# A change to a kernel

A Trainium2 kernel in raw Bass. Each change is traced through the code before it is run; then its result is given, and at the end why.

## The inputs

From the reference program:

~~~python
D_MODEL = 1024
BATCH = 1
SEQ = 1024
DEPTH = 1
CHUNK = 64
LEFT_CHUNKS = 8
BAND = LEFT_CHUNKS + 1
CONV_WIDTH = D_MODEL // 2
CONV_GROUP = 64
CONV_GROUPS = CONV_WIDTH // CONV_GROUP
CONV_K = 3
HEAD_DIM = 64
N_HEADS = (D_MODEL - CONV_WIDTH) // HEAD_DIM
ATTN_WIDTH = N_HEADS * HEAD_DIM
MIX_WIDTH = CONV_WIDTH + ATTN_WIDTH
IN_COLS = 3 * CONV_WIDTH + 3 * ATTN_WIDTH
REL_CLIP = 128
REL_TABLE = (CHUNK - 1) + REL_CLIP + 1
D_FF = 4 * D_MODEL
EPS = 1e-6
NEG_INF = -1e30
kernel_name = "hybrid_conv_chunkattn_block"
_drawn_inputs = setup_inputs
def setup_inputs(seed: int = 0) -> dict:
    key = jax.random.key(seed)
    ks = jax.random.split(key, 16)
    f32 = jnp.float32
    nrm = lambda k, shp, sc: jax.random.normal(k, shp, f32) * sc
    gain = lambda k, shp: 1.0 + 0.01 * jax.random.normal(k, shp, f32)
    return {
        "x": jax.random.normal(ks[0], (BATCH, SEQ, D_MODEL), f32),
        "norm_mix_g": gain(ks[1], (DEPTH, D_MODEL)),
        "w_in": nrm(ks[2], (DEPTH, D_MODEL, IN_COLS), D_MODEL ** -0.5),
        "conv_w": nrm(ks[3], (DEPTH, CONV_K, CONV_WIDTH), CONV_K ** -0.5),
        "conv_b": nrm(ks[4], (DEPTH, CONV_WIDTH), 0.01),
        "q_norm_g": gain(ks[5], (DEPTH, HEAD_DIM)),
        "k_norm_g": gain(ks[6], (DEPTH, HEAD_DIM)),
        "rel_bias": nrm(ks[7], (DEPTH, N_HEADS, REL_TABLE), 0.1),
        "conv_out_g": gain(ks[8], (DEPTH, CONV_WIDTH)),
        "attn_out_g": gain(ks[9], (DEPTH, ATTN_WIDTH)),
        "w_out": nrm(ks[10], (DEPTH, MIX_WIDTH, D_MODEL), MIX_WIDTH ** -0.5),
        "norm_mlp_g": gain(ks[11], (DEPTH, D_MODEL)),
        "w_mlp_in": nrm(ks[12], (DEPTH, D_MODEL, D_FF), D_MODEL ** -0.5),
        "w_mlp_out": nrm(ks[13], (DEPTH, D_FF, D_MODEL), D_FF ** -0.5),
    }
def setup_inputs(seed=0):
    import zlib
    import numpy as np
    out = dict(_drawn_inputs(seed))
    spreads = {}
    factors = {'norm_mix_g': 3.826,
     'conv_b': 64.0,
     'q_norm_g': 8.0,
     'k_norm_g': 8.0,
     'conv_out_g': 58.037,
     'attn_out_g': 56.689,
     'norm_mlp_g': 36.648,
     'rel_bias': 5.814}
    for name, (base, spread) in spreads.items():
        noise = np.random.default_rng([zlib.crc32(name.encode()), seed]).standard_normal(out[name].shape)
        drawn = base * np.exp(spread * noise) if base else spread * noise
        out[name] = __import__('jax').numpy.asarray(drawn.astype(out[name].dtype))
    for name, factor in factors.items():
        out[name] = (out[name] * factor).astype(out[name].dtype)
    return out
~~~

## The kernel

This version passes the check below. Parts that the changes do not touch are left out, as marked.

~~~python
import concourse.bass as bass
from concourse import mybir
from contextlib import ExitStack
F32 = mybir.dt.float32
F32R = mybir.dt.float32r
ALU = mybir.AluOpType
ACT = mybir.ActivationFunctionType
AX = mybir.AxisListType
P = 128
SEQ = 1024
DM = 1024
FF = 4 * DM
CHUNK = 64
LEFT = 8
CW = DM // 2
HD = 64
NHEAD = CW // HD
NTAB = 192
CLIP = 128
EPS = 1e-6
NEG = -1e30
NT = SEQ // P
KD = DM // P
HALF = 512
NH2 = SEQ // HALF
NPAIR = CW // P
PAIR = P // HD
MAXB = LEFT * CHUNK // P + 1
BANDW = MAXB * P
UNITS = NT * PAIR
FT = 4
NFB = FF // (FT * P)
REVW = BANDW + P - 1
VARY = BANDW - 2 * P
SKEW = REVW - VARY
PASSES = ((0, 0), (0, 1), (1, 0))
HI, LO = 0, 1
CBASE = {"q": 3 * CW, "k": 4 * CW, "v": 5 * CW, "C": CW, "H": 2 * CW, "B": 0}
ORDER = ("q", "k", "v", "C", "H", "B")
NW = len(ORDER)
NSLOT = 3
def build(nc, x, norm_mix_g, w_in, conv_w, conv_b, q_norm_g, k_norm_g, rel_bias,
          conv_out_g, attn_out_g, w_out, norm_mlp_g, w_mlp_in, w_mlp_out, out):
    ctx = ExitStack()
    with ctx:
        BASE = 16512
        KB = 1024
        RA, RB, RC, RD, RE = (BASE + KB * o for o in (0, 64, 96, 128, 192))
        def plan(at):
            cur = [at]
            def put(name, shape, dt):
                size = 4
                for n in shape[1:]:
                    size *= n
                t = nc.alloc_sbuf_tensor_at(name, list(shape), dt, offset=cur[0])
                cur[0] += (size + 31) // 32 * 32
                return t
            return put, cur
        actT = nc.alloc_sbuf_tensor_at("actT", [P, 2, KD, SEQ], F32R, offset=RA)
        xin = nc.alloc_sbuf_tensor_at("xin", [P, NT, DM], F32, offset=RB)
        ymix = nc.alloc_sbuf_tensor_at("ymix", [P, NT, KD, P], F32, offset=RB)
        put, top = plan(RB)
        w1 = put("w1", [P, 2, 2, KD, P], F32R)
        relu = put("relu", [P, 2, HALF], F32)
        hsq = put("hsq", [P, 2, HALF], F32)
        assert top[0] <= RC
        h = nc.alloc_sbuf_tensor_at("h", [P, NT, DM], F32, offset=RC)
        put, top = plan(RC)
        qT = put("qT", [P, 2, SEQ], F32R)
        zs = put("zs", [P, 3, HALF], F32)
        sq = put("sq", [P, 3, HALF], F32)
        cs = put("cs", [P, HALF], F32)
        ub = put("ub", [P, HALF + 2], F32)
        on = put("on", [P, 2, HALF], F32)
        osq_at = top[0]
        osq = put("osq", [P, HALF], F32)
        assert top[0] <= RD
        vT = nc.alloc_sbuf_tensor_at("vT", [P, HALF], F32, offset=osq_at)
        wo = nc.alloc_sbuf_tensor_at("wo", [P, KD, 2, DM], F32R, offset=RD)
        hid = nc.alloc_sbuf_tensor_at("hid", [P, 2, FT, SEQ], F32R, offset=RD)
        w2 = nc.alloc_sbuf_tensor_at("w2", [P, 2, FT, DM], F32R, offset=RD + 32 * KB)
        put, top = plan(RD)
        wsl = put("wsl", [P, NSLOT, 2, KD, P], F32R)
        WO_EARLY = NSLOT
        kT = put("kT", [P, 2, SEQ], F32R)
        V = put("V", [P, NT, PAIR, 2, HD], F32R)
        bias = put("bias", [P, PAIR, BANDW], F32)
        prob = put("prob", [P, 2, BANDW], F32)
        pT = put("pT", [P, 2, BANDW], F32R)
        sqh = put("sqh", [P, 2, HALF], F32R)
        sql = put("sql", [P, 2, HALF], F32R)
        uT = put("uT", [P, 2, P], F32)
        assert top[0] <= RE
        woraw = nc.alloc_sbuf_tensor_at("woraw", [P, 2 * KD, SEQ], F32, offset=RA)
        junk = nc.alloc_sbuf_tensor_at("junk", [P, DM], F32, offset=RD + 52 * KB)
        rb = nc.alloc_sbuf_tensor_at("rb", [NHEAD, NTAB], F32, offset=RD + 57 * KB)
        rev = nc.alloc_sbuf_tensor_at("rev", [NHEAD, REVW], F32, offset=RD + 58 * KB)
        put, top = plan(RE)
        raw = put("raw", [P, 2, KD * P], F32)
        gB = put("gB", [P, DM], F32)
        ident = put("ident", [P, P], F32)
        ones = put("ones", [P, P], F32R)
        prm_all = put("prm_all", [P, 6, NPAIR], F32)
        prm = put("prm", [P, 6], F32)
        gqk = put("gqk", [P, 2], F32)
        eps = put("eps", [P, 1], F32)
        ssx = put("ssx", [P, NT], F32)
        sdx = put("sdx", [P, NT], F32)
        rsx = put("rsx", [P, NT], F32)
        negm = put("negm", [P, UNITS], F32)
        esum = put("esum", [P, UNITS], F32)
        orl = put("orl", [P, 8], F32)
        oss = put("oss", [P, 8], F32)
        osd = put("osd", [P, 8], F32)
        ors = put("ors", [P, 8], F32)
        assert top[0] <= nc.sbuf_usable_end
        def col(t):
            c = (t + NT // 2) % NT * P
            return slice(c, c + P)
        W0, W1_, W2_, CB, CG, AG = range(6)
        PJ = ctx.enter_context(nc.psum_tensor("PJ", [P, 2, HALF], F32))
        SC = ctx.enter_context(nc.psum_tensor("SC", [P, 2 * HALF], F32))
        PT = ctx.enter_context(nc.psum_tensor("PT", [P, 2 * HALF], F32))
        OB = ctx.enter_context(nc.psum_tensor("OB", [P, HALF], F32))
        SS = ctx.enter_context(nc.psum_tensor("SS", [P, HALF], F32))
        UP, UQ = OB[:, 0:2 * P].rearrange("p (b c) -> p b c", b=2), OB[:, 2 * P:4 * P]
        MM2BANK = [SC[:, 0:HALF], SC[:, HALF:2 * HALF], PT[:, 0:HALF], PT[:, HALF:2 * HALF], OB[:, :], SS[:, :]]
        revd = nc.dram_tensor("revd", [NHEAD, REVW], F32, kind="Internal").ap()
        skewd = nc.dram_tensor("skewd", [NHEAD, P, SKEW], F32, kind="Internal").ap()
        names = """
        x_in g_in prm_in rel_in rev_out skew_out bias_in x_again g_again out_written
        consts act_warm passed mask_set masks_ok prm_g rev_built
        ssx_done sdx_done rsx_done xs_done tr_done xhi_done xlo_done junk_done
        whi_done w_ready proj_done ones_done vt_done sc_done pt_done pv_done us_done uq_done oq_done ot_done
        prm_ready halo_done sql_done rs_done zn_done rsc_done znc_done qklo_done vlo_done u_done t1_done t2_done t3_done y_done
        sm_done ptlo_done rl_done osc_done osq_done oss_done ors_done on_done
        zs_done sq_done sqh_done hi_done vcopy_done cs_done vhi_done exp_done pthi_done ss_read osd_done
        wohi_done wo_ready woq_ready ymhi_done ym_ready mix_done hadd_done
        mm1_done mm2_done relu_done hsq_done hhi_done hlo_done acc_done
        """.split()
        s = {n: ctx.enter_context(nc.semaphore(n)) for n in names}
        PRIMED = 3
        def wait_alone(eng, sem, value):
            eng.wait_ge(sem, value)
            eng.sem_inc(s["passed"], 1)
        x_in = [ctx.enter_context(nc.semaphore(f"x_in{i}")) for i in range(NT)]
        raw_in = [ctx.enter_context(nc.semaphore(f"raw_in{i}")) for i in range(2)]
        wor_in = [ctx.enter_context(nc.semaphore(f"wor_in{i}")) for i in range(KD)]
        xr_in = [ctx.enter_context(nc.semaphore(f"xr_in{i}")) for i in range(NT)]
        x_t = x[0].rearrange("(t p) d -> p t d", p=P)
        out_t = out[0].rearrange("(t p) d -> p t d", p=P)
        w_in_t = w_in[0].rearrange("(k p) c -> p k c", p=P)
        w1_t = w_mlp_in[0].rearrange("(k p) f -> p k f", p=P)
        raw_k = raw[:, :, :].rearrange("p r (k c) -> p r k c", c=P)
        N_B = NPAIR * NW
        POOL_WO = (0, 1, 2, 4, 6)
        VEC_WO = (3, 5, 7)
        RAW_B = N_B // 2
        G = 2 * NW
        D_ORDER = (("w1", 0), ("w1", 1), ("w2", 0), ("w2", 1), ("w1", 2), ("w2", 2), ("w1", 3), ("w2", 3))
        ND = len(D_ORDER)
        block = ctx.enter_context(nc.Block())
        @block.sync
        def _(sp):
            def load_in(it, w, more=0):
                cols = bass.ds(it * P + (CBASE[ORDER[w]] + more * P), P)
                sp.dma_start(raw_k[:, w % 2], w_in_t[:, :, cols]).then_inc(raw_in[w % 2], 16)
            for t in range(NT):
                sp.dma_start(xin[:, t, :], x_t[:, t, :]).then_inc(x_in[t], 16)
                if t == 0:
                    sp.dma_start(gB[:, :], bass.AP(norm_mix_g.tensor, 0, [[0, P], [1, DM]])).then_inc(s["g_in"], 16)
                if t in (1, 3):
                    load_in(0, t // 2)
            for i, g in enumerate((q_norm_g, k_norm_g)):
                for r in range(PAIR):
                    sp.dma_start(gqk[r * HD:(r + 1) * HD, i:i + 1], g.rearrange("o d -> d o"),
                                 allow_slow_non_contiguous=True).then_inc(s["prm_in"], 16)
            for j, g in ((W0, conv_w[0, 0]), (W1_, conv_w[0, 1]), (W2_, conv_w[0, 2]), (CB, conv_b[0]),
                         (CG, conv_out_g[0]), (AG, attn_out_g[0])):
                sp.dma_start(prm_all[:, j, :], g.rearrange("(i p) -> p i", p=P),
                             allow_slow_non_contiguous=True).then_inc(s["prm_in"], 16)
            sp.wait_ge(s["rev_built"], 3)
            sp.dma_start(revd, rev[:, :]).then_inc(s["rev_out"], 16)
            with sp.Fori(1, NPAIR) as nxt:
                for w in range(2, NW + 2):
                    sp.wait_ge(s["w_ready"], nxt * NW + (w - 1 - NW))
# ... lines 187 to 194 left out
            def load_mlp(b, j, more=0):
                kind, f = D_ORDER[j]
                f += more * FT
                if kind == "w1":
                    sp.dma_start(raw_k[:, j % 2], w1_t[:, :, bass.ds(b * (FT * P) + f * P, P)]).then_inc(raw_in[j % 2], 16)
                else:
                    sp.dma_start(raw[:, j % 2, :], w_mlp_out[0, bass.ds(b * (FT * P) + f * P, P), :]).then_inc(raw_in[j % 2], 16)
            for j in range(2):
                sp.wait_ge(s["w_ready"], N_B - 1 + j)
                load_mlp(0, j)
            for t in range(NT):
                if t == 0:
                    sp.wait_ge(s["sc_done"], NPAIR * UNITS)
                if t == 2:
                    sp.wait_ge(s["qklo_done"], NPAIR * 4)
                if t == 3:
                    sp.wait_ge(s["mix_done"], 1)
                sp.dma_start(h[:, t, :], x_t[:, t, :]).then_inc(xr_in[t], 16)
            sp.dma_start(gB[:, :], bass.AP(norm_mlp_g.tensor, 0, [[0, P], [1, DM]])).then_inc(s["g_again"], 16)
            with sp.Fori(2, NFB + 1) as nxt:
                for j in range(2, ND + 2):
                    sp.wait_ge(s["w_ready"], nxt * ND + (N_B + j - 1 - 2 * ND))
                    load_mlp(nxt, j % ND, -2 if j < ND else -1)
            for j in range(2, ND):
                sp.wait_ge(s["w_ready"], N_B + (NFB - 1) * ND + j - 1)
                load_mlp(NFB - 1, j)
            for t in range(NT):
                sp.wait_ge(s["acc_done"], (NFB - 1) * 2 * NT + 2 * (t + 1))
                sp.dma_start(out_t[:, t, :], h[:, t, :]).then_inc(s["out_written"], 16)
            sp.wait_ge(s["out_written"], 16 * NT)
        @block.gpsimd
        def _(pool):
            nc.gpsimd.memset(ident[:, :], 0.0).then_inc(s["consts"], 1)
            pool.wait_ge(s["consts"], 1)
            nc.gpsimd.affine_select(out=ident[:, :], in_=ident[:, :], compare_op=ALU.not_equal, fill=1.0, base=0,
                                    pattern=[[-1, P]], channel_multiplier=1).then_inc(s["consts"], 1)
            with pool.Fori(0, NPAIR) as it:
                for w in range(NW):
                    sl = w % NSLOT
                    pool.wait_ge(raw_in[w % 2], it * (NW // 2 * 16) + 16 * (w // 2 + 1))
                    wait_alone(pool, s["proj_done"], it * G + (PRIMED + (w + 1 if w >= NSLOT else w - 2)))
                    nc.gpsimd.tensor_copy(wsl[:, sl, HI], raw_k[:, w % 2]).then_inc(s["whi_done"], 1)
                    pool.wait_ge(s["whi_done"], it * NW + (w + 1))
                    nc.gpsimd.tensor_tensor(wsl[:, sl, LO], raw_k[:, w % 2], wsl[:, sl, HI].bitcast(F32),
                                            ALU.subtract).then_inc(s["w_ready"], 1)
            for k in POOL_WO:
                pool.wait_ge(s["wohi_done"], k + 1)
                nc.gpsimd.tensor_tensor(wo[:, k, LO, :].rearrange("p (a c) -> p a c", a=2), woraw[:, 2 * k:2 * k + 2, 0:HALF],
                                        wo[:, k, HI, :].rearrange("p (a c) -> p a c", a=2).bitcast(F32), ALU.subtract
                                        ).then_inc(s["woq_ready"], 1)
            pool.wait_ge(s["tr_done"], NT + NT // 2)
            with pool.Fori(0, NFB) as b:
                for j, (kind, f) in enumerate(D_ORDER):
                    pool.wait_ge(raw_in[j % 2], b * (ND // 2 * 16) + 16 * (RAW_B + j // 2 + 1))
                    if kind == "w1":
                        wait_alone(pool, s["mm1_done"], b * (2 * FT) + (PRIMED + 2 * f - 2))
                        hi, lo, src = w1[:, f % 2, HI], w1[:, f % 2, LO], raw_k[:, j % 2]
                    else:
                        wait_alone(pool, s["mm2_done"], b * (2 * NT) + 1)
                        hi, lo, src = w2[:, HI, f], w2[:, LO, f], raw[:, j % 2, :]
                    nc.gpsimd.tensor_copy(hi, src).then_inc(s["whi_done"], 1)
                    pool.wait_ge(s["whi_done"], b * ND + (N_B + j + 1))
                    nc.gpsimd.tensor_tensor(lo, src, hi.bitcast(F32), ALU.subtract).then_inc(s["w_ready"], 1)
        GROUPS = (("q", 0), ("k", 0), ("v", 0), ("q", 1), ("k", 1), ("v", 1),
                  ("C", 0), ("H", 0), ("B", 0), ("C", 1), ("H", 1), ("B", 1))
        QKGROUP = (0, 1, 3, 4)
        TURN = (-1, 0, 2, 3, 4, 6)
        OTURN = (5, 9)
        LAST_OTURN = 7
        NLEAD = 4
        REST = (G - NLEAD) * 3 * KD
        FILL = (15,) * 12 + (12,) * 4
        FILL_LAST = (14,) * 12 + (12, 12, 0, 0)
        def half(n):
            return slice(n * HALF, (n + 1) * HALF)
        def zbuf(n):
            return n % 2 if n < 4 else 2
        def keys(u):
            return min(u // 2 + 1, MAXB)
        def score_at(u):
            return P if keys(u) == MAXB else 0
        @block.scalar
        def _(act):
            act.sem_inc(s["ss_read"], 2)
            act.dma_start(rb[:, :], rel_bias[0]).then_inc(s["rel_in"], 16)
            act.wait_ge(s["masks_ok"], 3)
            act.activation(osd[:, 0:1], eps[:, 0:1], ACT.Sqrt).then_inc(s["act_warm"], 1)
            def x_stats(t):
                act.wait_ge(x_in[t], 16)
                if t:
                    act.wait_ge(s["ssx_done"], t)
                act.activation(junk[:, :], xin[:, t, :], ACT.Square, accum_out=ssx[:, t:t + 1]).then_inc(s["ssx_done"], 1)
                act.wait_ge(s["ssx_done"], t + 1)
                act.activation(sdx[:, t:t + 1], ssx[:, t:t + 1], ACT.Sqrt, bias=eps[:, 0:1],
                               scale=1.0 / DM).then_inc(s["sdx_done"], 1)
            def x_hi(t):
                act.wait_ge(s["tr_done"], t + 1)
                act.activation(actT[:, HI, :, t * P:(t + 1) * P],
                               (SC, PT)[t % 2][:, :].rearrange("p (k c) -> p k c", c=P), ACT.Copy).then_inc(s["xhi_done"], 1)
            for t in range(NT):
                x_stats(t)
                if t >= 2:
                    x_hi(t - 2)
            def squares(it, n, src):
                act.activation(sq[:, zbuf(n)], src, ACT.Square).then_inc(s["sq_done"], 1)
                act.activation(sqh[:, n % 2], src, ACT.Square).then_inc(s["sqh_done"], 1)
            def take(it, n):
                if n >= 2:
                    act.wait_ge(s["qklo_done"], it * 4 + (n - 1))
                g = QKGROUP[n]
                act.wait_ge(s["proj_done"], it * G + (PRIMED + g + 1))
                act.activation(zs[:, n % 2], PJ[:, g % 2], ACT.Copy).then_inc(s["zs_done"], 1)
                squares(it, n, PJ[:, g % 2])
            def deviation(it, n):
                act.wait_ge(s["ones_done"], it * 6 + (n + 1))
                act.activation(sq[:, zbuf(n)], SS[:, :], ACT.Sqrt, bias=eps[:, 0:1], scale=1.0 / HD).then_inc(s["ss_read"], 1)
            def qk_hi(it, n):
                act.wait_ge(s["zn_done"], it * 4 + (n + 1))
                act.activation((qT, kT)[n % 2][:, HI, half(n // 2)], zs[:, n % 2], ACT.Copy).then_inc(s["hi_done"], 1)
            def v_copy(it, n):
                g = 2 + 3 * n
                act.wait_ge(s["proj_done"], it * G + (PRIMED + g + 1))
                act.activation(vT[:, :], PJ[:, g % 2], ACT.Copy).then_inc(s["vcopy_done"], 1)
            def v_hi(it, n):
                act.wait_ge(s["vt_done"], it * 2 + (n + 1))
                act.activation(V[:, 4 * n:4 * n + 4, :, HI],
                               PT[:, HALF:SEQ].rearrange("p (t a d) -> p t a d", t=4, a=PAIR), ACT.Copy
                               ).then_inc(s["vhi_done"], 1)
            def c_copy(it, n):
                g = 6 + 3 * n
                act.wait_ge(s["proj_done"], it * G + (PRIMED + g + 1))
                if n:
                    act.wait_ge(s["u_done"], it * 2 + 1)
                act.activation(cs[:, :], PJ[:, g % 2], ACT.Copy).then_inc(s["cs_done"], 1)
            def exps(it, u):
                L = P * keys(u)
                act.wait_ge(s["sm_done"], it * UNITS + (u + 1))
                act.activation(prob[:, u % 2, 0:L], prob[:, u % 2, 0:L], ACT.Exp, bias=negm[:, u:u + 1], scale=-1.0,
                               accum_out=esum[:, u:u + 1]).then_inc(s["exp_done"], 1)
            def pt_hi(it, u):
                L = P * keys(u)
                act.wait_ge(s["pt_done"], it * UNITS + (u + 1))
                act.activation(pT[:, HI, 0:L], PT[:, 0:L], ACT.Copy).then_inc(s["pthi_done"], 1)
            def o_dev(it, g):
                act.wait_ge(s["oss_done"], it * 2 + (g + 1))
                act.activation(osd[:, :], oss[:, :], ACT.Sqrt, bias=eps[:, 0:1], scale=1.0 / HD).then_inc(s["osd_done"], 1)
            def o_store(it, g):
                act.wait_ge(s["ot_done"], it * 2 + (g + 1))
                act.activation(ymix[:, 4 * g:4 * g + 4, bass.ds(it + NPAIR, 1), :].rearrange("p t o c -> p t (o c)"),
                               SS[:, :].rearrange("p (t c) -> p t c", c=P), ACT.Copy,
                               scale=prm[:, AG:AG + 1]).then_inc(s["ss_read"], 1)
            def bias_load(it):
                for lo, hi, c0 in ((0, HD, 0), (HD, P, CHUNK)):
                    c1 = BANDW - CHUNK if lo == 0 else BANDW
                    act.dma_start(bias[lo:hi, :, c0:VARY],
                                  bass.AP(revd.tensor, it * (PAIR * REVW), [[0, hi - lo], [REVW, PAIR], [1, VARY - c0]])
                                  ).then_inc(s["bias_in"], 16)
                    act.dma_start(bias[lo:hi, :, VARY:c1],
                                  bass.AP(skewd.tensor, it * (PAIR * P * SKEW) + (lo * (SKEW - 1) + P - 1),
                                          [[SKEW - 1, hi - lo], [P * SKEW, PAIR], [1, c1 - VARY]])
                                  ).then_inc(s["bias_in"], 16)
            def ym_hi(t):
                act.activation(actT[:, HI, :, col(t)], ymix[:, t], ACT.Copy).then_inc(s["ymhi_done"], 1)
            def wo_hi(k):
                act.wait_ge(wor_in[k], 16)
                act.activation(wo[:, k, HI, :].rearrange("p (a c) -> p a c", a=2), woraw[:, 2 * k:2 * k + 2, 0:HALF], ACT.Copy
                               ).then_inc(s["wohi_done"], 1)
            def iteration(it, last):
                exps(it, 0)
                for u in range(UNITS):
                    if u + 1 < UNITS:
                        exps(it, u + 1)
                    pt_hi(it, u)
                    if u == 0:
                        take(it, 2)
                    if u == 1:
                        deviation(it, 2)
                    if u == 2:
                        take(it, 3)
                    if u == 3:
                        qk_hi(it, 2)
                        v_copy(it, 1)
                    if u == 4:
                        deviation(it, 3)
                        v_hi(it, 1)
                    if u == 5:
                        c_copy(it, 0)
                    if u == 6:
                        qk_hi(it, 3)
                    if u == 9:
                        act.wait_ge(s["y_done"], it * 2 + 1)
                        squares(it, 4, zs[:, 2])
                    if u == 10:
                        o_dev(it, 0)
                        c_copy(it, 1)
                    if u == 11:
                        deviation(it, 4)
                    if u == 12:
                        o_store(it, 0)
                    if u == 13 and last:
                        act.wait_ge(s["proj_done"], PRIMED + NPAIR * G)
                        act.wait_ge(s["ss_read"], it * 8 + (OTURN[0] + 3))
                        act.wait_ge(s["znc_done"], it * 2 + 1)
                        ym_hi(0)
                        wo_hi(0)
                    if u == 13:
                        act.wait_ge(s["y_done"], it * 2 + 2)
                        squares(it, 5, zs[:, 2])
                    if u == 14 and not last:
                        take(it + 1, 0)
                        deviation(it, 5)
                    if u == 14 and last:
                        ym_hi(1)
                        wo_hi(1)
                if not last:
                    deviation(it + 1, 0)
                    take(it + 1, 1)
                    bias_load(it + 1)
                    qk_hi(it + 1, 0)
                    deviation(it + 1, 1)
                    o_dev(it, 1)
                    v_copy(it + 1, 0)
                    qk_hi(it + 1, 1)
                    v_hi(it + 1, 0)
                    o_store(it, 1)
                else:
                    wo_hi(2)
                    deviation(it, 5)
                    act.wait_ge(s["pv_done"], NPAIR * UNITS)
                    wo_hi(3)
                    wo_hi(4)
                    o_dev(it, 1)
                    for k in range(5, KD):
                        wo_hi(k)
                    o_store(it, 1)
                    act.wait_ge(s["znc_done"], 2 * NPAIR)
                    act.activation(osd[:, 0:1], eps[:, 0:1], ACT.Copy).then_inc(s["mix_done"], 1)
                    ym_hi(2)
                    ym_hi(3)
            act.wait_ge(s["rev_out"], 16)
            act.dma_start(skewd, bass.AP(revd.tensor, VARY, [[REVW, NHEAD], [0, P], [1, SKEW]])).then_inc(s["skew_out"], 16)
            take(0, 0)
            x_hi(NT - 2)
            x_hi(NT - 1)
            take(0, 1)
            deviation(0, 0)
            qk_hi(0, 0)
            deviation(0, 1)
            v_copy(0, 0)
            act.wait_ge(s["skew_out"], 16)
            bias_load(0)
            v_hi(0, 0)
            qk_hi(0, 1)
            with act.Fori(0, NPAIR - 1) as it:
                iteration(it, False)
            iteration(NPAIR - 1, True)
            def hn_hi(t):
                act.wait_ge(s["tr_done"], NT + t + 1)
                act.activation(actT[:, HI, :, col(t)],
                               (PT, SC)[t % 2][:, :].rearrange("p (k c) -> p k c", c=P), ACT.Copy).then_inc(s["xhi_done"], 1)
            for t in range(NT):
                act.wait_ge(s["hadd_done"], 2 * t + 2)
                act.wait_ge(s["ym_ready"], t + 1)
                act.activation(ymix[:, t].rearrange("p k c -> p (k c)"), h[:, t, :], ACT.Square,
                               accum_out=ssx[:, t:t + 1]).then_inc(s["ssx_done"], 1)
                act.wait_ge(s["ssx_done"], NT + t + 1)
                act.activation(sdx[:, t:t + 1], ssx[:, t:t + 1], ACT.Sqrt, bias=eps[:, 0:1],
                               scale=1.0 / DM).then_inc(s["sdx_done"], 1)
                if t + 4 < NT:
                    ym_hi(t + 4)
                if t >= 1:
                    hn_hi(t - 1)
            hn_hi(NT - 1)
            with act.Fori(0, NFB) as b:
                def h_relu(g):
                    act.wait_ge(s["mm1_done"], b * (2 * FT) + (PRIMED + g + 1))
                    act.activation(relu[:, g % 2], PJ[:, g % 2], ACT.Relu).then_inc(s["relu_done"], 1)
                def h_hi(g):
                    act.wait_ge(s["hsq_done"], b * (2 * FT) + (g + 1))
                    act.activation(hid[:, HI, g // 2, half(1 - g % 2)], hsq[:, g % 2], ACT.Copy
                                   ).then_inc(s["hhi_done"], 1)
                for g in range(2 * FT):
                    h_relu(g)
                    h_hi(g)
        @block.vector
        def _(dve):
            vec = nc.vector
            vec.memset(eps[:, :], EPS).then_inc(s["masks_ok"], 1)
            vec.memset(bias[0:HD, :, BANDW - CHUNK:BANDW], NEG).then_inc(s["masks_ok"], 1)
            vec.memset(bias[HD:P, :, 0:CHUNK], NEG).then_inc(s["masks_ok"], 1)
            vec.memset(ones[:, :].bitcast(F32), 0.0).then_inc(s["mask_set"], 1)
            dve.wait_ge(s["mask_set"], 1)
# ... lines 487 to 494 left out
            def x_scale(t):
                dve.wait_ge(s["sdx_done"], t + 1)
                vec.reciprocal(rsx[:, t:t + 1], sdx[:, t:t + 1]).then_inc(s["rsx_done"], 1)
                dve.wait_ge(s["rsx_done"], t + 1)
                vec.scalar_tensor_tensor(xin[:, t, :], xin[:, t, :], rsx[:, t:t + 1], gB[:, :],
                                         ALU.mult, ALU.mult).then_inc(s["xs_done"], 1)
            def lo_part(t, cols, banks=(SC, PT)):
                vec.tensor_tensor(actT[:, LO, :, cols], banks[t % 2][:, :].rearrange("p (k c) -> p k c", c=P),
                                  actT[:, HI, :, cols].bitcast(F32), ALU.subtract).then_inc(s["xlo_done"], 1)
# ... lines 504 to 509 left out
            def squares_lo(it, n):
                dve.wait_ge(s["sqh_done"], it * 6 + (n + 1))
                vec.tensor_tensor(sql[:, n % 2], sq[:, zbuf(n)], sqh[:, n % 2].bitcast(F32), ALU.subtract
                                  ).then_inc(s["sql_done"], 1)
            def inverse(it, n, part=None, extra=0):
                b = zbuf(n)
                c = slice(0, HALF) if part is None else slice(part * (HALF // 2), (part + 1) * (HALF // 2))
                if part != 1:
                    dve.wait_ge(s["ss_read"], it * 8 + (TURN[n] + 3 + extra))
                op = vec.reciprocal(sq[:, b, c], sq[:, b, c])
                if part != 0:
                    op.then_inc(s["rs_done" if n < 4 else "rsc_done"], 1)
            def qk_scale(it, n):
                dve.wait_ge(s["rs_done"], it * 4 + (n + 1))
                vec.scalar_tensor_tensor(zs[:, n % 2], zs[:, n % 2], gqk[:, n % 2:n % 2 + 1], sq[:, n % 2],
                                         ALU.mult, ALU.mult).then_inc(s["zn_done"], 1)
            def qk_lo(it, n):
                dst = (qT, kT)[n % 2]
                dve.wait_ge(s["hi_done"], it * 4 + (n + 1))
                vec.tensor_tensor(dst[:, LO, half(n // 2)], zs[:, n % 2], dst[:, HI, half(n // 2)].bitcast(F32),
                                  ALU.subtract).then_inc(s["qklo_done"], 1)
            def conv_gate(it, n):
                g = 7 + 3 * n
                dve.wait_ge(s["proj_done"], it * G + (PRIMED + g + 1))
                dve.wait_ge(s["cs_done"], it * 2 + (n + 1))
                dve.wait_ge(s["halo_done"], it * 2 + (n + 1))
                vec.tensor_tensor(ub[:, 2:HALF + 2], PJ[:, g % 2], cs[:, :], ALU.mult).then_inc(s["u_done"], 1)
# ... lines 537 to 556 left out
            def conv_out(it, n):
                g = 8 + 3 * n
                dve.wait_ge(s["proj_done"], it * G + (PRIMED + g + 1))
                vec.tensor_tensor(zs[:, 2], PJ[:, g % 2], zs[:, 2], ALU.mult).then_inc(s["y_done"], 1)
            def conv_scale(it, n):
                dve.wait_ge(s["rsc_done"], it * 2 + (n + 1))
                vec.scalar_tensor_tensor(ymix[:, 4 * n:4 * n + 4, bass.ds(it, 1), :].rearrange("p t o c -> p t (o c)"),
                                         zs[:, 2].rearrange("p (t c) -> p t c", c=P), prm[:, CG:CG + 1],
                                         sq[:, 2].rearrange("p (t c) -> p t c", c=P), ALU.mult, ALU.mult
                                         ).then_inc(s["znc_done"], 1)
            def v_lo(it, n):
                dve.wait_ge(s["vhi_done"], it * 2 + (n + 1))
                t = slice(4 * n, 4 * n + 4)
                vec.tensor_tensor(V[:, t, :, LO], PT[:, HALF:SEQ].rearrange("p (t a d) -> p t a d", t=4, a=PAIR),
                                  V[:, t, :, HI].bitcast(F32), ALU.subtract).then_inc(s["vlo_done"], 1)
            def scores(it, u):
                L = P * keys(u)
                wait_alone(dve, s["sc_done"], it * UNITS + (u + 1))
                c0 = score_at(u)
                vec.tensor_tensor_reduce(out=prob[:, u % 2, 0:L], in0=SC[:, c0:c0 + L], in1=bias[:, u % 2, BANDW - L:BANDW],
                                         scale=-1.0, scalar=3.0e38, op0=ALU.add, op1=ALU.min,
                                         accum_out=negm[:, u:u + 1]).then_inc(s["sm_done"], 1)
            def pt_lo(it, u):
                L = P * keys(u)
                dve.wait_ge(s["pthi_done"], it * UNITS + (u + 1))
                vec.tensor_tensor(pT[:, LO, 0:L], PT[:, 0:L], pT[:, HI, 0:L].bitcast(F32), ALU.subtract
                                  ).then_inc(s["ptlo_done"], 1)
            def u_sum(it, u):
                dve.wait_ge(s["pv_done"], it * UNITS + (u + 1))
                if u >= 2:
                    dve.wait_ge(s["uq_done"], it * UNITS + (u - 1))
                vec.tensor_reduce(uT[:, u % 2], UP.rearrange("p b c -> p c b"), AX.X, ALU.add
                                  ).then_inc(s["us_done"], 1)
            og = on[:, :, :].rearrange("p g (u d) -> p g u d", d=HD)
            def o_sum(it, j):
                dve.wait_ge(s["uq_done"], it * UNITS + 2 * (j + 1))
                vec.tensor_reduce(og[:, j // 4, 2 * (j % 4):2 * (j % 4) + 2], UQ.rearrange("p (u a d) -> p u d a", u=2, a=2),
                                  AX.X, ALU.add).then_inc(s["oq_done"], 1)
            def per_unit(a):
                return a[:, :].rearrange("p (u o) -> p u o", o=1).broadcast_to([P, 8, HD])
            def o_scale(it, g):
                dve.wait_ge(s["exp_done"], it * UNITS + 8 * (g + 1))
                vec.reciprocal(orl[:, :], esum[:, 8 * g:8 * g + 8]).then_inc(s["rl_done"], 1)
                dve.wait_ge(s["rl_done"], it * 2 + (g + 1))
                dve.wait_ge(s["oq_done"], it * (UNITS // 2) + 4 * (g + 1))
                vec.tensor_tensor(og[:, g], og[:, g], per_unit(orl), ALU.mult).then_inc(s["osc_done"], 1)
                dve.wait_ge(s["osc_done"], it * 2 + (g + 1))
                vec.tensor_tensor(osq[:, :], on[:, g], on[:, g], ALU.mult).then_inc(s["osq_done"], 1)
                dve.wait_ge(s["osq_done"], it * 2 + (g + 1))
                vec.tensor_reduce(oss[:, :], osq[:, :].rearrange("p (u d) -> p u d", d=HD), AX.X, ALU.add
                                  ).then_inc(s["oss_done"], 1)
            def o_norm(it, g):
                dve.wait_ge(s["osd_done"], it * 2 + (g + 1))
                vec.reciprocal(ors[:, :], osd[:, :]).then_inc(s["ors_done"], 1)
                dve.wait_ge(s["ors_done"], it * 2 + (g + 1))
                vec.tensor_tensor(og[:, g], og[:, g], per_unit(ors), ALU.mult).then_inc(s["on_done"], 1)
            def ym_lo(t):
                dve.wait_ge(s["ymhi_done"], t + 1)
                vec.tensor_tensor(actT[:, LO, :, col(t)], ymix[:, t], actT[:, HI, :, col(t)].bitcast(F32), ALU.subtract
                                  ).then_inc(s["ym_ready"], 1)
            def wo_lo(k):
                dve.wait_ge(s["wohi_done"], k + 1)
                vec.tensor_tensor(wo[:, k, LO, :].rearrange("p (a c) -> p a c", a=2), woraw[:, 2 * k:2 * k + 2, 0:HALF],
                                  wo[:, k, HI, :].rearrange("p (a c) -> p a c", a=2).bitcast(F32), ALU.subtract
                                  ).then_inc(s["wo_ready"], 1)
            def extras(it, at, last):
# ... lines 623 to 672 left out
                if at == "13b":
                    conv_out(it, 1)
                if at == "14a" and not last:
                    squares_lo(it, 5)
                if at == "14a" and last:
                    ym_lo(0)
                if at == "15a" and last:
                    ym_lo(1)
                    squares_lo(it, 5)
                if at == "15a" and not last:
                    squares_lo(it + 1, 0)
                    inverse(it, 5, 0)
                if at == "15b" and not last:
                    inverse(it, 5, 1)
            def iteration(it, last):
# ... lines 688 to 692 left out
                for u in range(UNITS):
                    if u % 2 and u >= 3:
                        o_sum(it, (u - 3) // 2)
                    if u + 1 < UNITS:
# ... lines 697 to 748 left out
            for t in range(NT):
                dve.wait_ge(xr_in[t], 16)
                for a in range(2):
                    if t == NT - 1 and a == 1:
                        dve.wait_ge(s["mm2_done"], 1)
                    else:
# ... lines 755 to 771 left out
                def h_square(g):
                    dve.wait_ge(s["relu_done"], b * (2 * FT) + (g + 1))
                    vec.scalar_tensor_tensor(hsq[:, g % 2], PJ[:, g % 2], 0.0, relu[:, g % 2], ALU.max, ALU.mult
                                             ).then_inc(s["hsq_done"], 1)
                def h_lo(g):
                    dve.wait_ge(s["hhi_done"], b * (2 * FT) + (g + 1))
                    c = half(1 - g % 2)
                    vec.tensor_tensor(hid[:, LO, g // 2, c], hsq[:, g % 2], hid[:, HI, g // 2, c].bitcast(F32),
                                      ALU.subtract).then_inc(s["hlo_done"], 1)
# ... lines 781 to 789 left out
        def _(pe):
            mm = nc.tensor.matmul
            pe.sem_inc(s["proj_done"], PRIMED)
            pe.sem_inc(s["mm1_done"], PRIMED)
            pe.wait_ge(s["consts"], 2)
            def x_transpose(t):
                pe.wait_ge(s["xs_done"], t + 1)
                if t >= 2:
                    pe.wait_ge(s["xlo_done"], t - 1)
                bank = (SC, PT)[t % 2]
                for k in range(KD):
                    last = nc.tensor.transpose(bank[:, k * P:(k + 1) * P], xin[:, t, k * P:(k + 1) * P], ident[:, :])
                last.then_inc(s["tr_done"], 1)
            def group_product(it, g, r, first=False, cols=slice(0, HALF)):
                kind, hf = GROUPS[g]
                w, k, (a, b) = ORDER.index(kind), r // 3, PASSES[r % 3]
                if r == 0:
                    if hf == 0:
                        pe.wait_ge(s["w_ready"], it * NW + (w + 1))
                    if g in (0, 1):
                        if not first:
                            pe.wait_ge(s[("u_done", "y_done")[g]], it * 2)
                    else:
# ... lines 813 to 816 left out
                        pe.wait_ge(s[sem], it * per + count)
                c = slice(hf * HALF + cols.start, hf * HALF + cols.stop)
                last = mm(PJ[:, g % 2, cols], wsl[:, w % NSLOT, a, k], actT[:, b, k, c],
                          start=(r == 0), stop=(r == 3 * KD - 1))
                if r == 3 * KD - 1 and cols.stop == HALF:
                    last.then_inc(s["proj_done"], 1)
            def sum_squares(it, n, extra=0):
                pe.wait_ge(s["sql_done"], it * 6 + (n + 1))
                pe.wait_ge(s["ss_read"], it * 8 + (TURN[n] + 2 + extra))
                mm(SS[:, :], ones[:, :], sqh[:, n % 2], start=True, stop=False)
                mm(SS[:, :], ones[:, :], sql[:, n % 2], start=False, stop=True).then_inc(s["ones_done"], 1)
# ... lines 828 to 843 left out
            def prob_transpose(it, u):
                pe.wait_ge(s["exp_done"], it * UNITS + (u + 1))
                if u == 8:
                    pe.wait_ge(s["vlo_done"], it * 2 + 2)
                if u:
                    pe.wait_ge(s["ptlo_done"], it * UNITS + u)
                for j in range(keys(u)):
                    last = nc.tensor.transpose(PT[:, j * P:(j + 1) * P], prob[:, u % 2, j * P:(j + 1) * P], ident[:, :])
                last.then_inc(s["pt_done"], 1)
            def prob_v(it, u):
# ... lines 854 to 856 left out
                if u == 0:
                    pe.wait_ge(s["vlo_done"], it * 2 + 1)
                if u % 2 == 0 and u:
                    pe.wait_ge(s["oq_done"], it * (UNITS // 2) + u // 2)
                for j in range(nb):
# ... lines 862 to 865 left out
            def u_transpose(it, u):
                pe.wait_ge(s["us_done"], it * UNITS + (u + 1))
                nc.tensor.transpose(UQ[:, u % 2 * P:(u % 2 + 1) * P], uT[:, u % 2], ident[:, :]).then_inc(s["uq_done"], 1)
            def o_transpose(it, g, turn):
                pe.wait_ge(s["on_done"], it * 2 + (g + 1))
                pe.wait_ge(s["ss_read"], it * 8 + (turn + 2))
                for t in range(4):
                    last = nc.tensor.transpose(SS[:, t * P:(t + 1) * P], on[:, g, t * P:(t + 1) * P], ident[:, :])
                last.then_inc(s["ot_done"], 1)
            def w_out_products(t, hf, k):
                for n, (a, b) in enumerate(PASSES):
                    last = mm(SC[:, half(hf)] if t == 1 else PJ[:, hf], actT[:, a, k, col(t)], wo[:, k, b, half(hf)],
                              start=(k == 0 and n == 0), stop=(k == KD - 1 and n == 2))
                if k == KD - 1:
                    last.then_inc(s["mm2_done" if t == NT - 1 and hf else "proj_done"], 1)
            def w_out_both(k, tiles=(0, 1)):
                for t in tiles:
                    if k == 0:
                        pe.wait_ge(s["ym_ready"], t + 1)
                    if t == 0:
                        mine, sem = (POOL_WO, "woq_ready") if k in POOL_WO else (VEC_WO, "wo_ready")
                        pe.wait_ge(s[sem], mine.index(k) + 1)
                    for hf in range(2):
                        w_out_products(t, hf, k)
            def v_transpose(it, n):
                pe.wait_ge(s["vcopy_done"], it * 2 + (n + 1))
                for t in range(4):
                    last = nc.tensor.transpose(PT[:, HALF + t * P:HALF + (t + 1) * P], vT[:, t * P:(t + 1) * P], ident[:, :])
                last.then_inc(s["vt_done"], 1)
            def iteration(it, last):
                n = 0
                def fill(count):
                    nonlocal n
                    for m in range(n, n + count):
                        g = NLEAD + m // (3 * KD)
                        group_product(it + g // G, g % G, m % (3 * KD))
                    n += count
                def extras(at):
                    if at == "1a":
                        sum_squares(it, 2)
                    if at == "4a":
                        sum_squares(it, 3)
                    if at == "4b":
                        v_transpose(it, 1)
                    if at == "10b":
                        sum_squares(it, 4)
                    if at == "12a":
                        o_transpose(it, 0, OTURN[0])
                    if at == "14b" and not last:
                        sum_squares(it, 5)
                    if at == "15b" and not last:
                        sum_squares(it + 1, 0)
                    if last:
                        if at == "15a":
                            w_out_both(0, (0,))
                        if at == "15b":
                            w_out_both(0, (1,))
                            w_out_both(1, (0,))
                score(it, 0)
                fill(4)
                for u in range(UNITS):
                    count = (FILL_LAST if last else FILL)[u] - (4 if u == 0 else 0)
                    if u >= 2:
                        u_transpose(it, u - 2)
                    if u + 1 < UNITS:
                        score(it, u + 1)
                    fill(count // 2)
                    extras(f"{u}a")
                    if u >= 1:
                        prob_v(it, u - 1)
                    prob_transpose(it, u)
                    fill(count - count // 2)
                    extras(f"{u}b")
                if not last:
                    rest = REST + 4 * 3 * KD - n
                    fill(rest - 54)
                    u_transpose(it, UNITS - 2)
                    prob_v(it, UNITS - 1)
                    fill(8)
                    u_transpose(it, UNITS - 1)
                    fill(10)
                    sum_squares(it + 1, 1)
                    fill(18)
                    v_transpose(it + 1, 0)
                    fill(12)
                    o_transpose(it, 1, OTURN[1])
                    fill(6)
                else:
                    assert n == REST
                    u_transpose(it, UNITS - 2)
                    prob_v(it, UNITS - 1)
                    sum_squares(it, 5)
                    w_out_both(1, (1,))
                    u_transpose(it, UNITS - 1)
                    for k in range(2, KD):
                        w_out_both(k)
                        if k == 4:
                            o_transpose(it, 1, LAST_OTURN)
            for t in range(3):
                x_transpose(t)
            pe.wait_ge(s["xlo_done"], 2)
            for r in range(3 * KD):
                if r == 18:
                    x_transpose(3)
                group_product(0, 0, r, first=True, cols=slice(0, HALF // 2))
            pe.wait_ge(s["xlo_done"], 4)
            for r in range(3 * KD):
                if r == 12:
                    x_transpose(4)
                group_product(0, 0, r, first=True, cols=slice(HALF // 2, HALF))
            pe.wait_ge(s["mask_set"], 3)
            for g in (1,):
                for r in range(3 * KD):
                    if r in (4, 12, 20):
                        x_transpose(5 + r // 8)
                    group_product(0, g, r, first=True)
                if g:
                    sum_squares(0, 0, 1)
            for r in range(3 * KD):
                group_product(0, 2, r)
            sum_squares(0, 1, 1)
            pe.wait_ge(s["xlo_done"], NT)
            for r in range(3 * KD):
                group_product(0, 3, r)
                if r == 10:
                    v_transpose(0, 0)
            with pe.Fori(0, NPAIR - 1) as it:
                iteration(it, False)
            iteration(NPAIR - 1, True)
            def h_transpose(t):
                pe.wait_ge(s["xs_done"], NT + t + 1)
                if t >= 2:
                    pe.wait_ge(s["xlo_done"], NT + t - 1)
                bank = (PT, SC)[t % 2]
                for k in range(KD):
                    last = nc.tensor.transpose(bank[:, k * P:(k + 1) * P], ymix[:, t, k, :], ident[:, :])
                last.then_inc(s["tr_done"], 1)
            for t in range(2, NT):
                pe.wait_ge(s["ym_ready"], t + 1)
                for hf in range(2):
                    pe.wait_ge(s["hadd_done"], 2 * t - 1 + hf if t > 2 else 1 + hf)
                    for k in range(KD):
                        w_out_products(t, hf, k)
                if t == 2:
                    h_transpose(0)
                h_transpose(t - 1)
            def mm1(b, g, r0=0, r1=3 * KD):
                f = g // 2
                if r0 == 0:
                    if g % 2 == 0:
                        pe.wait_ge(s["w_ready"], b * ND + (N_B + D_ORDER.index(("w1", f)) + 1))
                    if g >= 2:
                        pe.wait_ge(s["hsq_done"], b * (2 * FT) + (g - 1))
                for r in range(r0, r1):
                    k, (x0, x1) = r // 3, PASSES[r % 3]
                    last = mm(PJ[:, g % 2], w1[:, f % 2, x0, k], actT[:, x1, k, half(1 - g % 2)],
                              start=(r == 0), stop=(r == 3 * KD - 1))
                if r1 == 3 * KD:
                    last.then_inc(s["mm1_done"], 1)
            def mm2(t, a, f):
                for n, (x0, x1) in enumerate(PASSES):
                    last = mm(MM2BANK[2 * (t % 3) + a], hid[:, x0, f, col(t)], w2[:, x1, f, half(a)],
                              start=(f == 0 and n == 0), stop=(f == FT - 1 and n == 2))
                if f == FT - 1:
                    last.then_inc(s["mm2_done"], 1)
            def mlp_block(b):
                for g in range(1, 2 * FT):
                    mm1(b, g)
                pe.wait_ge(s["w_ready"], b * ND + (N_B + ND))
                for fs in (range(FT - 1), range(FT - 1, FT)):
                    pe.wait_ge(s["hlo_done"], b * (2 * FT) + (2 * fs[-1] + 1))
                    for t in range(2):
                        for a in range(2):
                            for f in fs:
                                mm2(t, a, f)
                pe.wait_ge(s["hlo_done"], b * (2 * FT) + 2 * FT)
                for t in range(2, NT):
                    for a in range(2):
                        if t >= 3:
                            pe.wait_ge(s["acc_done"], b * (2 * NT) + (2 * (t - 3) + a + 1))
                        for f in range(FT):
                            mm2(t, a, f)
            pe.wait_ge(s["xlo_done"], NT + NT // 2)
            pe.wait_ge(s["hadd_done"], 2 * NT - 1)
            mm1(0, 0, 0, 15)
            h_transpose(NT - 1)
            mm1(0, 0, 15, 3 * KD)
            pe.wait_ge(s["hadd_done"], 2 * NT)
            pe.wait_ge(s["xlo_done"], 2 * NT)
            with pe.Fori(0, NFB - 1) as b:
                mlp_block(b)
                mm1(b + 1, 0)
            mlp_block(NFB - 1)
_INS = ["x", "norm_mix_g", "w_in", "conv_w", "conv_b", "q_norm_g", "k_norm_g", "rel_bias",
        "conv_out_g", "attn_out_g", "w_out", "norm_mlp_g", "w_mlp_in", "w_mlp_out"]
def kernel(**inputs):
    import numpy as np
    import concourse.bacc as bacc
    from concourse.bass_utils import run_bass_kernel_spmd
    nc = bacc.Bacc("TRN2", target_bir_lowering=False, num_devices=1)
    arrays, args = {}, []
    for name in _INS:
        a = np.ascontiguousarray(inputs[name])
        arrays[f"in_{name}"] = a
        args.append(nc.dram_tensor(f"in_{name}", a.shape, mybir.dt.from_np(a.dtype), kind="ExternalInput").ap())
    args.append(nc.dram_tensor("out_0", (1, SEQ, DM), F32, kind="ExternalOutput").ap())
    build(nc, *args)
    r = run_bass_kernel_spmd(nc, [arrays], core_ids=[0])
    return r.results[0]["out_0"]
~~~

## The check

Each version is built for the chip and then run in the instruction-level simulator with its race detector on. The run must end, and the outputs must be finite and agree with the reference within bounds. A version can fail by a data race, a semaphore race, a deadlock, NaN or inf, wrong values, a read of memory that it has not written, or a refusal by the build. The simulator fills memory that was never written with NaN and refuses most reads of bytes that still belong to an earlier tile.

## Change 1, to the kernel above

~~~diff
--- before.py
+++ after.py
@@ -72,10 +72,8 @@
         cs = put("cs", [P, HALF], F32)
         ub = put("ub", [P, HALF + 2], F32)
         on = put("on", [P, 2, HALF], F32)
-        osq_at = top[0]
         osq = put("osq", [P, HALF], F32)
         assert top[0] <= RD
-        vT = nc.alloc_sbuf_tensor_at("vT", [P, HALF], F32, offset=osq_at)
         wo = nc.alloc_sbuf_tensor_at("wo", [P, KD, 2, DM], F32R, offset=RD)
         hid = nc.alloc_sbuf_tensor_at("hid", [P, 2, FT, SEQ], F32R, offset=RD)
         w2 = nc.alloc_sbuf_tensor_at("w2", [P, 2, FT, DM], F32R, offset=RD + 32 * KB)
@@ -113,7 +111,8 @@
         oss = put("oss", [P, 8], F32)
         osd = put("osd", [P, 8], F32)
         ors = put("ors", [P, 8], F32)
-        assert top[0] <= nc.sbuf_usable_end
+        vT = put("vT", [P, HALF], F32)
+        assert top[0] <= nc.sbuf_usable_end, (top[0], nc.sbuf_usable_end)
         def col(t):
             c = (t + NT // 2) % NT * P
             return slice(c, c + P)
@@ -263,7 +262,7 @@
         LAST_OTURN = 7
         NLEAD = 4
         REST = (G - NLEAD) * 3 * KD
-        FILL = (15,) * 12 + (12,) * 4
+        FILL = (14,) * 8 + (15,) * 8
         FILL_LAST = (14,) * 12 + (12, 12, 0, 0)
         def half(n):
             return slice(n * HALF, (n + 1) * HALF)
@@ -412,8 +411,8 @@
                     bias_load(it + 1)
                     qk_hi(it + 1, 0)
                     deviation(it + 1, 1)
+                    v_copy(it + 1, 0)
                     o_dev(it, 1)
-                    v_copy(it + 1, 0)
                     qk_hi(it + 1, 1)
                     v_hi(it + 1, 0)
                     o_store(it, 1)
@@ -947,9 +946,8 @@
                     sum_squares(it + 1, 1)
                     fill(18)
                     v_transpose(it + 1, 0)
-                    fill(12)
+                    fill(18)
                     o_transpose(it, 1, OTURN[1])
-                    fill(6)
                 else:
                     assert n == REST
                     u_transpose(it, UNITS - 2)
@@ -1006,8 +1004,8 @@
                     pe.wait_ge(s["hadd_done"], 2 * t - 1 + hf if t > 2 else 1 + hf)
                     for k in range(KD):
                         w_out_products(t, hf, k)
-                if t == 2:
-                    h_transpose(0)
+                    if t == 2 and hf == 0:
+                        h_transpose(0)
                 h_transpose(t - 1)
             def mm1(b, g, r0=0, r1=3 * KD):
                 f = g // 2
~~~

### Trace

1. Hunks in the diff's order.
 - `vT` leaves its alias on `osq` (region RC).
 - `vT` becomes the last `put` in region RE (2048 bytes per partition), and the assert gains a message.
 - `FILL` changes from 15×12, 12×4 to 14×8, 15×8.
 - ACT's non-last tail issues `v_copy(it + 1, 0)` before `o_dev(it, 1)`: PJ bank 0, `vT`, `vcopy_done`, `oss_done`, `osd`.
 - PE's tail becomes `fill(18)` then `o_transpose(it, 1, ...)`, with no closing `fill(6)`: PJ, SS, `proj_done`, `ot_done`.
 - `h_transpose(0)` moves between the two halves of t=2: PT, `ymix[:, 0]`, `xs_done`, `tr_done`.

2. Space in RE. RE = 16512 + 196608 = 213120. The sizes are raw 8192, gB 4096, ident 512, ones 512 (13312), prm_all 96 (13408), and prm, gqk, eps, ssx, sdx, rsx at 32 each (13600). Then negm and esum add 128 (13728), and orl, oss, osd, ors add 128 (13856). With `vT` the sum is 15904, so top = 229024. The Trainium skill's SBUF page gives 224 KiB = 229376 active bytes, with 16 KiB reserved as DMA scratch. BASE = 16512 lies just above 16384, so the reserve sits at the bottom. 352 bytes remain. The value of `sbuf_usable_end` is not printed.

3. Who uses `vT`. ACT's `v_copy` is the writer and PE's `v_transpose` the reader, after `vcopy_done`. No other tensor overlaps the new address. Is the write after read ordered? `v_copy(it, 1)` waits for `proj_done` of g=5. `v_transpose(it, 0)` stands earlier on PE, during g=3. `v_copy(it+1, 0)` waits for g=14 (counting on), and `v_transpose(it, 1)` stood at "4b". TensorE matmuls complete in program order by the tensor engine page, so each `proj_done` value covers the older transpose. `osq` is now touched by DVE alone, apart from the later `h` load.

4. Fill totals. REST = 8·24 = 192, and the iteration must emit 288 products. The new sum is 112 + 120 = 232, so `rest` = 56 and `fill(rest - 54)` = 2. The tail is 2 + 8 + 10 + 18 + 18 = 56. The old sum was 228, with 6 + 8 + 10 + 18 + 12 + 6 = 60. Both end at 288.

5. Group completion against the units. Cumulative new counts are 14 after u=0, 70 after u=4, 112 after u=7, 127, 142, 157, 172 after u=11, then 187, 202, 217, 232. `FILL_LAST` gives 14 through 112, then 126, 140, 154, 168, 180, 192.
 - g6 (72) completes at 5a in both.
 - g8 (120) completes at 8b in both (119 after 8a).
 - g9 (144) completes at 10a in both.
 - g10 (168) completes at 11b in both.
 - g11 (192) completes at 13a now, at 13b in the last iteration and at 12b in the old `FILL`. DVE uses it at "13b".
 
 Up to u=13 the new schedule lies between two schedules that ACT's unit order already serves.

6. Units 14 and 15 of a non-last iteration. g12 needs 216 products. After 14a the count is 209, and after 14b it is 217. `take(it + 1, 0)` on ACT at u=14 is met in 14b, after `prob_transpose(14)`. Product m=216 now also starts g=1 of the next iteration inside 14b. Does that block? It waits for `y_done >= (it+1)*2`, from `conv_out(it, 1)` at DVE "13b", which needs only g11. The next PE item, `sum_squares(it, 5)`, waits for `sql_done` from DVE "14a", which is later on DVE. The new wait is therefore implied by one that follows at once. It also waits for `w_ready >= (it+1)*6 + 2`. Pool's w=1 there needs `proj_done` of (it+1)·12 + 2, meaning g10 complete, plus raw data. No cycle arises, and PJ bank 1 is overwritten only after `conv_out` has read it.

7. The tail swap on ACT. PE counts are 234, `prob_v(15)`, 242, `u_transpose(15)`, 252, `sum_squares(it+1, 1)`, 270, `v_transpose`. g14 completes at 264, in `fill(18)`. ACT has passed `deviation(it + 1, 1)`, so PE is already past that `sum_squares`; `v_copy` then needs only g14. The first waits of g=2 and g=3 are partly hidden in `group_product`. `o_dev` needs `oss_done`, whose inputs include `u_transpose(15)`, already issued. No wait of `v_copy` depends on `o_dev`.

8. An ordering that the swap removes: `vcopy_done` used to imply `oss_done`, hence that DVE was past `pt_lo(it, 15)`. That operation reads PT columns 0:640, and `v_transpose` overwrites columns 512:1024. What orders them now? `prob_v(it, 15)` precedes `v_transpose` on PE and consumes `pT` LO, which `pt_lo(15)` writes. Its wait is among the left-out `prob_v` lines, but it is the only PE consumer that `ptlo_done` for unit 15 serves. On ACT, `pt_hi(15)` precedes `v_copy`. The PT overwrite closes on that data dependence. The write of V by `v_hi` waits for `vt_done`, which is behind `prob_v(15)`.

9. The longer fill before `o_transpose`. m=270..287 stay inside g15, so no group start is crossed. `o_transpose` waits for `on_done`, reached through `o_dev`, `osd_done` and `o_norm`; none needs the next iteration. `proj_done` for g15 now precedes `ot_done`. Its consumer `take(it+1, 2)` is behind `o_store(it, 1)` on ACT, which waits for `ot_done`. UP of the next `prob_v(0)` shares the OB bank with UQ, and PE has still passed `on_done`, which follows the last `o_sum`.

10. `h_transpose(0)` after half 0 of t=2. It waits for `xs_done >= 9`. Could DVE's scaling of tile 0 need PE's half 1 of t=2? The DVE lines are left out. The old PE order puts `h_transpose(2)` before the products of t=4 and `h_transpose(1)` before those of t=3. In a uniform DVE loop, tile s is thus scaled no later than the body of tile s+1. Tile 0 then needs only tile 1's additions, whose products were issued in `w_out_both`. ACT agrees: it reaches `hn_hi(0)` in its t=1 body, ahead of the statistics of tile 2. A special DVE case for tile 0 would break this, and nothing printed suggests one.

11. Memory for that move. PT's old readers are behind `prob_v(15)`, and t=2 products go to PJ, so no bank is shared. `tr_done` of 9 no longer covers half 1 of t=2. `hn_hi(0)` writes `actT` at `col(0)` = 512:640, while half 1 of t=2 reads `col(2)` = 768:896. `lo_part` for tile 0 also stays in `col(0)`. Half 1 still waits for `hadd_done >= 2`, protecting PJ bank 1. Pool's `tr_done >= 12` still means `h_transpose(3)`, whose place is unchanged.

12. Weighing. The address sum fits under the likely limit, the counts come to 288, and the trace finds no cycle through the new waits. The riskiest new access is `v_transpose(it+1, 0)` overwriting PT bank 1 without the `oss_done` chain; `prob_v(it, 15)` ahead of it on PE closes it, as far as its data dependence shows. The remaining doubts are DVE's hidden scaling order, where a fault would be a deadlock, and the 352-byte margin. The forecast is a pass.

Verdict before the run: it passes the check (chance of passing: 85 in 100).

### Result

The version passed the check.

## Why change 1 passed

A near version failed with a data race:

~~~text
RaceCondition: Single-core race (core 0)
WRITE(osq_62) without proper synchronization with prior op WRITE(vT_63) which is Activation instruction #111, but this WRITE is only synchronized with Activation instructions through #104.
Prior Instruction I-844 : ACT Activation wait:S[proj_done]>=R[Activation_tmp_841] out=[dt.float32@vT_63_set:[[512, 128], [1, 512]]] in=[dt.float32@PJ_set:[[1024, 128], [1, 512]], 0, 1, 0] func=ActivationFunctionType.Copy  update:S[vcopy_done]++1
[cut]
~~~

From that version to this one:

~~~diff
--- before.py
+++ after.py
@@ -73,8 +73,6 @@
         ub = put("ub", [P, HALF + 2], F32)
         on = put("on", [P, 2, HALF], F32)
-        osq_at = top[0]
         osq = put("osq", [P, HALF], F32)
         assert top[0] <= RD
-        vT = nc.alloc_sbuf_tensor_at("vT", [P, HALF], F32, offset=osq_at)
         wo = nc.alloc_sbuf_tensor_at("wo", [P, KD, 2, DM], F32R, offset=RD)
         hid = nc.alloc_sbuf_tensor_at("hid", [P, 2, FT, SEQ], F32R, offset=RD)
@@ -114,5 +112,6 @@
         osd = put("osd", [P, 8], F32)
         ors = put("ors", [P, 8], F32)
-        assert top[0] <= nc.sbuf_usable_end
+        vT = put("vT", [P, HALF], F32)
+        assert top[0] <= nc.sbuf_usable_end, (top[0], nc.sbuf_usable_end)
         def col(t):
             c = (t + NT // 2) % NT * P
@@ -1006,6 +1005,6 @@
                     for k in range(KD):
                         w_out_products(t, hf, k)
-                if t == 2:
-                    h_transpose(0)
+                    if t == 2 and hf == 0:
+                        h_transpose(0)
                 h_transpose(t - 1)
             def mm1(b, g, r0=0, r1=3 * KD):
~~~

The easiest place to break was the swap on ACT that issues `v_copy(it + 1, 0)` before `o_dev(it, 1)`.

In the passing kernel `vT` sits at `osq_at`, on the bytes of `osq`. There `act.wait_ge(s["oss_done"], it * 2 + (g + 1))` in `o_dev` came first. `oss_done` is raised by the `tensor_reduce` that reads `osq`, so DVE had finished with those bytes before ACT wrote `vT`.

After the swap `v_copy` waits only for `proj_done`, and nothing orders it against `o_scale(it, 1)` on DVE. The near version keeps the swap and the alias. Its message names exactly this pair: WRITE(osq_62) against the prior WRITE(vT_63), an Activation Copy from PJ that waits on `proj_done` and updates `vcopy_done`. It is likely `v_copy(it + 1, 0)` against the `osq` multiply in `o_scale(it, 1)`.

The line that keeps this version right is `vT = put("vT", [P, HALF], F32)` at the end of the RE region. No live tensor shares those bytes. Reuse of `vT` itself is ordered by `vcopy_done` towards PE and by later `proj_done` values back to ACT. The rule, that two engines' writes to the same bytes need a semaphore path between them, comes from the message. The chip was not run.

The trace in hindsight. The forecast was right. Step 3 decided it: it gives `vT` bytes of its own and finds `osq` touched by DVE alone apart from the later load. Step 8 saw that the swap drops the implied `oss_done`, but followed it only to PT and V. Neither step says that the old alias would have raced under the swap, and step 12 ranks PT as the riskiest access.

Recounted: top 229024, 352 bytes below 229376; fills 232 + 56 = 288; g14 complete at 264.

The pass shows, for the checker, that the top in step 2 fits under the limit, though not what the limit is, and that the DVE scaling order in step 10, which rested on left-out lines, does not deadlock. Step 8's PT ordering rested on the hidden waits of `prob_v`, and step 7 on partly hidden `group_product` waits; no fault was reported in either.

To carry over. When a copy is moved ahead of a wait on the same engine, list every buffer aliased with its destination and check whether that wait was what ordered the other user. Here only separate bytes for `vT` made the swap safe.
